# A change to a kernel

A Trainium2 kernel in Tile. Each change is traced through the code before it is run; then its result is given, and at the end why.

## The inputs

From the reference program:

~~~python
D_MODEL = 1024
BATCH = 1
SEQ = 2048
DEPTH = 1
PLE_DIM = 256
MIX_WIDTH = D_MODEL
HEAD_DIM = 64
ATT_WIDTH = MIX_WIDTH // 2
N_ATT_HEADS = ATT_WIDTH // HEAD_DIM
SG_WIDTH = MIX_WIDTH - ATT_WIDTH
N_SG_GROUPS = 8
SG_GROUP_DIM = SG_WIDTH // N_SG_GROUPS
CHUNK = 128
Q_BLOCK = 128
D_FF = 4 * D_MODEL
IN_PROJ_WIDTH = 3 * ATT_WIDTH + N_ATT_HEADS + 2 * SG_WIDTH
EPS = 1e-6
kernel_name = "hybrid_fox_gmlp_sandwich_ple"
_drawn_inputs = setup_inputs
def setup_inputs(seed: int = 0) -> dict:
    key = jax.random.key(seed)
    ks = jax.random.split(key, 24)
    n = jax.random.normal
    f32 = jnp.float32
    def gain(k, shape):
        return 1.0 + 0.05 * n(k, shape, f32)
    x = n(ks[0], (BATCH, SEQ, D_MODEL), f32)
    p = n(ks[1], (DEPTH, BATCH, SEQ, PLE_DIM), f32)
    w_in = n(ks[2], (DEPTH, D_MODEL, IN_PROJ_WIDTH), f32) * D_MODEL ** -0.5
    f_bias = (jnp.linspace(1.0, 5.0, N_ATT_HEADS, dtype=f32)[None, :]
              + 0.1 * n(ks[3], (DEPTH, N_ATT_HEADS), f32))
    sg_ln_g = gain(ks[4], (DEPTH, SG_WIDTH))
    sg_ln_b = 0.02 * n(ks[5], (DEPTH, SG_WIDTH), f32)
    sg_w = n(ks[6], (DEPTH, N_SG_GROUPS, CHUNK, CHUNK), f32) * CHUNK ** -0.5
    sg_b = 1.0 + 0.02 * n(ks[7], (DEPTH, N_SG_GROUPS, CHUNK), f32)
    att_out_g = gain(ks[8], (DEPTH, ATT_WIDTH))
    sg_out_g = gain(ks[9], (DEPTH, SG_WIDTH))
    w_out = n(ks[10], (DEPTH, MIX_WIDTH, D_MODEL), f32) * MIX_WIDTH ** -0.5
    pre_mix_g = gain(ks[11], (DEPTH, D_MODEL))
    post_mix_g = gain(ks[12], (DEPTH, D_MODEL))
    pre_ffn_g = gain(ks[13], (DEPTH, D_MODEL))
    post_ffn_g = gain(ks[14], (DEPTH, D_MODEL))
    w_ff1 = n(ks[15], (DEPTH, D_MODEL, D_FF), f32) * D_MODEL ** -0.5
    w_ff2 = n(ks[16], (DEPTH, D_FF, D_MODEL), f32) * D_FF ** -0.5
    ple_w = n(ks[17], (DEPTH, PLE_DIM, D_MODEL), f32) * PLE_DIM ** -0.5
    ple_gate_w = n(ks[18], (DEPTH, D_MODEL, D_MODEL), f32) * D_MODEL ** -0.5
    ple_gate_b = 0.02 * n(ks[19], (DEPTH, D_MODEL), f32)
    return {"x": x, "p": p, "w_in": w_in, "f_bias": f_bias,
            "sg_ln_g": sg_ln_g, "sg_ln_b": sg_ln_b, "sg_w": sg_w, "sg_b": sg_b,
            "att_out_g": att_out_g, "sg_out_g": sg_out_g, "w_out": w_out,
            "pre_mix_g": pre_mix_g, "post_mix_g": post_mix_g,
            "pre_ffn_g": pre_ffn_g, "post_ffn_g": post_ffn_g,
            "w_ff1": w_ff1, "w_ff2": w_ff2,
            "ple_w": ple_w, "ple_gate_w": ple_gate_w, "ple_gate_b": ple_gate_b}
def setup_inputs(seed=0):
    import zlib
    import numpy as np
    out = dict(_drawn_inputs(seed))
    spreads = {}
    factors = {'sg_ln_g': 25.573, 'sg_ln_b': 59.997, 'sg_b': 45.445, 'ple_gate_b': 29.08}
    for name, (base, spread) in spreads.items():
        noise = np.random.default_rng([zlib.crc32(name.encode()), seed]).standard_normal(out[name].shape)
        drawn = base * np.exp(spread * noise) if base else spread * noise
        out[name] = __import__('jax').numpy.asarray(drawn.astype(out[name].dtype))
    for name, factor in factors.items():
        out[name] = (out[name] * factor).astype(out[name].dtype)
    return out
~~~

## The kernel

This version passes the check below. Parts that the changes do not touch are left out, as marked.

~~~python
from contextlib import ExitStack
import concourse.bass as bass
import concourse.tile as tile
from concourse import mybir
from concourse.masks import make_identity
from concourse._compat import with_exitstack
F32 = mybir.dt.float32
F32R = mybir.dt.float32r
AF = mybir.ActivationFunctionType
ALU = mybir.AluOpType
AX = mybir.AxisListType
PSUM = bass.MemoryType.PSUM
DRAM = bass.MemoryType.DRAM
P = 128
S = 2048
D = 1024
H = 8
HD = 64
AW = 512
FF = 4096
PLE = 256
NT = S // P
TB = 512
NB = S // TB
KC = D // P
EPS = 1e-6
NEG = -1e30
@with_exitstack
def trunk(ctx, tc, x, p, w_in, f_bias, sg_ln_g, sg_ln_b, sg_w, sg_b, att_out_g, sg_out_g,
# ... lines 30 to 32 left out
    def pool(stack, name, bufs=1, space=None, side="left"):
        kw = {} if space is None else {"space": space}
        return stack.enter_context(tc.tile_pool(name=name, bufs=bufs, side=side, reuse_waits="tile", **kw))
    sc, ve, po, pe, sy = nc.scalar, nc.vector, nc.gpsimd, nc.tensor, nc.sync
# ... lines 37 to 39 left out
    dram = ctx.enter_context(tc.tile_pool(name="dram", bufs=1, space=DRAM))
    qS = dram.tile([H, P + 2, S], F32, name="qS")
    kS = dram.tile([H, P + 2, S], F32, name="kS")
    vS = dram.tile([H, P, NT, P], F32, name="vS")
    ysS = dram.tile([P, NT, 4, 2, P], F32, name="ysS")
    attS = dram.tile([S, AW], F32, name="attS")
    hS = dram.tile([S, D], F32, name="hS")
    yS = dram.tile([S, D], F32, name="yS")
    cS = dram.tile([KC, P, S], F32, name="cS")
    jS = dram.tile([7, 2, P, 2, 512], F32, name="jS")
    hidS = dram.tile([FF // P, P, S], F32, name="hidS")
    const = ctx.enter_context(tc.tile_pool(name="const", bufs=1))
    ident = const.tile([P, P], F32, name="ident")
    make_identity(nc, ident)
    mhalf = const.tile([P, 8], F32, name="mhalf")
    ve.memset(mhalf, -0.5)
    hr_all = const.tile([P, NT], F32, name="hr_all")
    mix_stack = ExitStack()
    const1 = mix_stack.enter_context(tc.tile_pool(name="const1", bufs=1))
    widep = mix_stack.enter_context(tc.tile_pool(name="widep", bufs=1))
    c_all = const1.tile([P, NT, H], F32, name="c_all")
    c0_all = const1.tile([P, NB, H], F32, name="c0_all")
    dmask_r = const1.tile([P, P], F32R, name="dmask")
# ... lines 63 to 66 left out
    ident_r = const1.tile([P, P], F32R, name="ident_r")
    ve.tensor_copy(ident_r, ident)
    def bcast(pool, name, v, n):
        t = pool.tile([P, n], F32, name=name)
        sy.dma_start(t, v[0].partition_broadcast(P))
        return t
    def per_part(pool, name, v, n):
        t = pool.tile([P, n], F32, name=name)
        sy.dma_start(t, v[0].rearrange("(k p) -> p k", p=P))
        return t
    def split(dst, src, hi="pool", lo="dve"):
        if hi == "pool":
            po.tensor_scalar(dst[:, 0], src, 1.0, 0.0, ALU.mult, ALU.add)
        elif hi == "act":
            sc.copy(dst[:, 0], src)
        else:
            ve.tensor_copy(dst[:, 0], src)
        e = {"dve": ve, "pool": po}[lo]
        e.tensor_tensor(dst[:, 1], src, dst[:, 0].bitcast(F32), ALU.subtract)
    def mm3(ps, l, r, first, last):
        pe.matmul(ps, l[0], r[0], start=first, stop=False)
        pe.matmul(ps, l[0], r[1], start=False, stop=False)
        pe.matmul(ps, l[1], r[0], start=False, stop=last)
    def rstd_of(pool, ss, n, width, name="rstd"):
        r = pool.tile([P, n], F32, name=name)
        ve.tensor_scalar(r, ss, 1.0 / width, EPS, ALU.mult, ALU.add)
        po.tensor_tensor(r, r, mhalf[:, :n], ALU.pow)
        return r
    def evac_split(dst, ps, scale, lo_out=None):
        sc.activation(dst[:, 0], ps, AF.Copy, scale=scale)
        ve.scalar_tensor_tensor(dst[:, 1], ps, scale, dst[:, 0].bitcast(F32), ALU.mult, ALU.subtract)
# ... lines 98 to 101 left out
    pM = pool(pmph, "pM", 2, PSUM)
    NKM = 2
    KM = [mst.tile([P, TB], F32R, name=f"KM{e}") for e in range(NKM)]
    QM = [mst.tile([P, TB], F32R, name=f"QM{e}") for e in range(2)]
# ... lines 106 to 109 left out
    def maxima(b):
        bs = slice(b * TB, (b + 1) * TB)
        def rows(h, mh):
            ps = pM.tile([P, 512], F32, name="pM")
            pe.transpose(ps[:8, :P], mh.rearrange("p a b -> p (a b)").bitcast(F32), ident)
            mr = msm.tile([8, P], F32, name="mr", bufs=1)
            sc.copy(mr, ps[:8, :P])
            for l in range(2):
                sy.dma_start(qS[h, P + l, bs].rearrange("(t i) -> t i", i=P), mr[4 * l:4 * l + 4])
        last = None
        ps = pM.tile([P, 512], F32, name="pM")
# ... lines 121 to 123 left out
        for h in range(H):
            q = QM[h % 2]
            sy.dma_start(q[:HD].bitcast(F32), qS[h, :HD, bs])
            mx = msm.tile([P, 4, 6], F32, name="mx")
            po.memset(mx, NEG)
            for c in range(b + 1):
# ... lines 130 to 133 left out
                for tt in range(4):
                    w = TB if c < b else P * (tt + 1)
                    ps = pM.tile([P, 512], F32, name="pM")
# ... lines 137 to 147 left out
            m = msm.tile([P, 4], F32, name="m")
            ve.tensor_reduce(m, mx, AX.X, ALU.max)
            ve.tensor_scalar(m, m, -1.0, c0_all[:, b, h:h + 1], ALU.mult, ALU.subtract)
            mh = msm.tile([P, 2, 4], F32R, name="mh")
# ... lines 152 to 157 left out
    def m_units(b):
        return H * (4 * (b + 1) + 1) + 1
    def put_v(b, tt, ps, st):
        evac_split(st, ps, 1.0)
        for hl in range(2):
            sy.dma_start(vS[:, :, 4 * b + tt, hl * HD:(hl + 1) * HD].rearrange("h p d -> p h d"),
                         st[:, hl].bitcast(F32).rearrange("p (h d) -> p h d", d=HD))
    class Filler:
        def __init__(self, gen, parts, ticks):
            self.gen, self.rate, self.due, self.left = gen, parts / max(1, ticks), 0.0, parts
        def tick(self):
            self.due += self.rate
            while self.due >= 1.0 and self.left:
                self.due -= 1.0
                self.left -= 1
                next(self.gen, None)
        def drain(self):
            for _ in self.gen:
                pass
    wide = [widep.tile([P, 2, 512], F32R, name=f"wide{e}") for e in range(16)]
    with ExitStack() as ph:
# ... lines 179 to 189 left out
        W_HI, W_LO = "act", "pool"
        g_pre = cst.tile([P, KC], F32, name="g_pre")
        g_sgo = cst.tile([P, 4], F32, name="g_sgo")
        fb = cst.tile([P, H], F32, name="fb")
        lng = cst.tile([P, AW], F32, name="lng")
        lnb = cst.tile([P, AW], F32, name="lnb")
        sgb = cst.tile([P, H], F32, name="sgb")
        ones = cst.tile([P, P], F32, name="ones")
        upper = cst.tile([P, P], F32, name="upper")
        sgwT = cst.tile([P, H, 2, P], F32R, name="sgwT")
        csum = cst.tile([P, NB + 1, H], F32, name="csum")
        def prep_consts():
            sy.dma_start(g_pre, pre_mix_g[0].rearrange("(k p) -> p k", p=P))
            sy.dma_start(fb, f_bias[0].partition_broadcast(P))
            sy.dma_start(g_sgo, sg_out_g[0].rearrange("(k p) -> p k", p=P))
            sy.dma_start(lng, sg_ln_g[0].partition_broadcast(P))
            sy.dma_start(lnb, sg_ln_b[0].partition_broadcast(P))
            sy.dma_start(sgb, sg_b[0].rearrange("g t -> t g"))
            ve.memset(csum[:, 0], 0.0)
            ve.memset(ones, 1.0)
            po.affine_select(out=upper, in_=ones, pattern=[[1, P]], compare_op=ALU.is_ge, fill=0.0,
                             base=0, channel_multiplier=-1)
        def prep_sgw():
            for g0 in (0, 4):
                ps = ptp.tile([P, 4, P], F32, name="tp")
                for g in range(4):
                    wn = wk.tile([P, P], F32, name="sgwn")
                    sy.dma_start(wn, sg_w[0, g0 + g])
                    po.affine_select(out=wn, in_=wn, pattern=[[-1, P]], compare_op=ALU.is_ge, fill=0.0,
                                     base=0, channel_multiplier=1)
                    pe.transpose(ps[:, g], wn, ident)
                sc.copy(sgwT[:, g0:g0 + 4, 0], ps)
                ve.tensor_tensor(sgwT[:, g0:g0 + 4, 1], ps, sgwT[:, g0:g0 + 4, 0].bitcast(F32), ALU.subtract)
        def x_load(b):
            st = {"xs": [], "ss": small.tile([P, 4, 2], F32, name="xss")}
            for tt in range(4):
                xt = xin.tile([P, D], F32, name="xt")
                r0 = b * TB + tt * P
                sy.dma_start(xt, x[r0:r0 + P])
                st["xs"].append(xt)
            return st
        def x_norm(st, parts):
            ss = st["ss"]
            for t0, t1 in parts:
                for tt in range(t0, t1):
                    for hf in range(2):
                        junk = sg1.tile([P, 512], F32, name="junk")
# ... lines 237 to 242 left out
                    ve.tensor_scalar(st["xs"][tt], st["xs"][tt], r[:, tt - t0:tt - t0 + 1], None, ALU.mult)
        def x_turn(st, b, kc, aT):
            ps = ptp.tile([P, 4, P], F32, name="tp")
            for tt in range(4):
                pe.transpose(ps[:, tt], st["xs"][tt][:, kc * P:(kc + 1) * P], ident)
            a = wide[b % 2 * KC + kc]
            evac_split(a, ps.rearrange("p a b -> p (a b)"), g_pre[:, kc:kc + 1])
            aT.append(a)
        def wgroup(c0, width, places=None):
            ts = []
            for kc in range(KC):
                raw = wrp.tile([P, 512], F32, name="wraw")
                sy.dma_start(raw[:, :width], w_in[kc * P:(kc + 1) * P, c0:c0 + width])
                t = places[kc] if places else wsp.tile([P, 2, 512], F32R, name="wsp")
                split(t[:, :, :width], raw[:, :width], hi=W_HI, lo=W_LO)
                ts.append(t)
            return ts
        GROUPS = ((2224, 344), (1880, 344), (1536, 344), (0, 512), (512, 512), (1024, 512))
        def block(b, aT, hooks, fill):
            ug = sg1.tile([P, 4, AW], F32, name="ug")
            gv = sg1.tile([P, 4, AW], F32, name="gv")
            s1 = small.tile([P, 4, 2], F32, name="s1")
            ss = small.tile([P, 4], F32, name="lnss")
            mu = small.tile([P, 4], F32, name="mu")
            zf = small.tile([P, 4, H], F32, name="zf")
            vn = sg1.tile([P, 2, 4, AW], F32R, name="vn")
            e = small.tile([P, 4, H], F32, name="lse")
            s_ = small.tile([P, 4, H], F32, name="lss")
            s2 = small.tile([P, 4, H], F32, name="lss2")
            pl = small.tile([P, 4, H], F32, name="lpl")
            car = small.tile([P, 5, H], F32, name="car")
            yss = small.tile([P, 4], F32, name="yss")
            ys = gv
            def v2_done(tt, ps):
                sc.activation(gv[:, tt, 168:], ps[:, :344], AF.Gelu_apprx_tanh, accum_out=s1[:, tt, 0:1])
            def uv_done(tt, ps):
                sc.activation(ug[:, tt, 336:], ps[:, :176], AF.Gelu_apprx_tanh)
                sc.activation(gv[:, tt, :168], ps[:, 176:344], AF.Gelu_apprx_tanh, accum_out=s1[:, tt, 1:2])
                ve.tensor_tensor(mu[:, tt:tt + 1], s1[:, tt, 0:1], s1[:, tt, 1:2], ALU.add)
                ve.tensor_scalar(mu[:, tt:tt + 1], mu[:, tt:tt + 1], -1.0 / AW, None, ALU.mult)
                ve.tensor_scalar(gv[:, tt], gv[:, tt], mu[:, tt:tt + 1], None, ALU.add)
                junk = sg1.tile([P, 512], F32, name="junk")
                sc.activation(junk, gv[:, tt], AF.Square, accum_out=ss[:, tt:tt + 1])
            def fu_done(tt, ps):
                ve.tensor_tensor(zf[:, tt], ps[:, :H], fb, ALU.add)
                sc.activation(ug[:, tt, :336], ps[:, H:344], AF.Gelu_apprx_tanh)
            def qk_done(dst, scale):
                def done(pr, ps):
                    st = stg.tile([P, 2, TB], F32R, name="stg")
                    evac_split(st, ps, scale)
                    for hl in range(2):
                        for o in range(2):
                            r0 = (hl if dst is qS else 1 - hl) * HD
                            sy.dma_start(dst[2 * pr + o, r0:r0 + HD, b * TB:(b + 1) * TB],
                                         st[o * HD:(o + 1) * HD, hl].bitcast(F32))
                return done
            def v_done(tt, ps):
                put_v(b, tt, ps, stg.tile([P, 2, TB], F32R, name="stg"))
# ... lines 301 to 319 left out
            def run_sum():
                ps = pmx.tile([P, 512], F32, name="pmx")
                pe.matmul(ps[:, :32], upper, pl.rearrange("p a h -> p (a h)"), start=True, stop=False)
                pe.matmul(ps[:, :32], ones, car[:, 0:4].rearrange("p a h -> p (a h)"), start=False, stop=True)
                ve.tensor_copy(c_all[:, 4 * b:4 * b + 4].rearrange("p a h -> p (a h)"), ps[:, :32])
            def turn_sum():
                ps = pmx.tile([P, 512], F32, name="pmx")
                for tt in range(4):
                    pe.transpose(ps[:H, tt * P:(tt + 1) * P], c_all[:, 4 * b + tt], ident)
                cT = small.tile([H, 2, TB], F32R, name="cT", bufs=1)
                evac_split(cT, ps[:H], -1.0)
                sy.dma_start(kS[:, P:, b * TB:(b + 1) * TB], cT.bitcast(F32))
            def layer_norm():
                r = rstd_of(small, ss, 4, AW, "lnr")
                for tt in range(4):
                    ve.scalar_tensor_tensor(gv[:, tt], gv[:, tt], r[:, tt:tt + 1], lng, ALU.mult, ALU.mult)
                    ve.tensor_tensor(gv[:, tt], gv[:, tt], lnb, ALU.add)
                    split(vn[:, :, tt], gv[:, tt])
            def mix(g2):
                ps = pmx.tile([P, 512], F32, name="pmx")
                for gg in range(2):
                    g = 2 * g2 + gg
                    gs = slice(g * HD, (g + 1) * HD)
                    o = ps[:, gg * 256:(gg + 1) * 256].rearrange("p (a d) -> p a d", d=HD)
                    mm3(o, (sgwT[:, g, 0], sgwT[:, g, 1]), (vn[:, 0, :, gs], vn[:, 1, :, gs]), True, True)
                    ve.scalar_tensor_tensor(ys[:, :, gs], o, sgb[:, g:g + 1], ug[:, :, gs], ALU.add, ALU.mult)
            def y_norm():
                for tt in range(4):
                    junk = sg1.tile([P, 512], F32, name="junk")
                    sc.activation(junk, ys[:, tt], AF.Square, accum_out=yss[:, tt:tt + 1])
                r = rstd_of(small, yss, 4, AW, "yr")
                for tt in range(4):
                    ve.tensor_scalar(ys[:, tt], ys[:, tt], r[:, tt:tt + 1], None, ALU.mult)
            def y_turn(fc):
                ps = ptp.tile([P, 4, P], F32, name="tp")
                for tt in range(4):
                    pe.transpose(ps[:, tt], ys[:, tt, fc * P:(fc + 1) * P], ident)
                st = stg.tile([P, 2, TB], F32R, name="stg")
                evac_split(st, ps.rearrange("p a b -> p (a b)"), g_sgo[:, fc:fc + 1])
                for hl in range(2):
                    sy.dma_start(ysS[:, 4 * b:4 * b + 4, fc, hl], st[:, hl].bitcast(F32).rearrange("p (t i) -> p t i", i=P))
# ... lines 361 to 368 left out
            for gi, (c0, width) in enumerate(GROUPS):
                if gi == 5 and b == NB - 1:
                    break
                for n in range(4):
                    ps = pacc.tile([P, 512], F32, name="pacc")
# ... lines 374 to 394 left out
        for kc in range(KC):
# ... lines 396 to 419 left out
    yp = pool(ph, "yp")
    wsm = pool(ph, "wsm", 2)
    pT = pool(ph, "pT", 1, PSUM)
    pW = pool(ph, "pW", 1, PSUM)
    acs = pool(aph, "acs", side="right")
    small = pool(aph, "small2", 2, side="right")
    pp = pool(aph, "pp", 5, side="right")
    accp = pool(aph, "accp", 2, side="right")
    pS = pool(aph, "pS", 2, PSUM, side="right")
# ... lines 429 to 431 left out
    KCOLS = 2 * S
    NQ = 3
    KA = acs.tile([P, KCOLS], F32R, name="KA")
    KS = acs.tile([P, KCOLS], F32R, name="KS")
    V = acs.tile([P, KCOLS // P, P], F32R, name="V")
    QB = [acs.tile([P, TB], F32R, name=f"QB{e}") for e in range(NQ)]
    QS = [acs.tile([P, TB], F32R, name=f"QS{e}") for e in range(NQ)]
    w_o = [wide[2 * kc:2 * kc + 2] for kc in range(KC)]
    def pad_q(e):
        po.memset(QB[e][HD:].bitcast(F32), 0.0)
    def pad_k(c):
        cs = slice(c * TB, (c + 1) * TB)
        po.memset(KA[HD:, cs].bitcast(F32), 0.0)
        po.memset(KA[HD:HD + 2, cs].bitcast(F32), 1.0)
# ... lines 446 to 449 left out
    def load_wo(n):
        kc, hs = n // 2, slice(n % 2 * 512, (n % 2 + 1) * 512)
        raw = yp.tile([P, 512], F32, name="xt2", bufs=2)
        sy.dma_start(raw, w_out[kc * P:(kc + 1) * P, hs])
        split(w_o[kc][n % 2], raw)
    blk = {}
    def bias_of(b):
        if b in blk:
            return blk[b]
        n = 4 * (b + 1)
        bias = small.tile([P, NT, H], F32, name="bias", bufs=2)
        ve.scalar_tensor_tensor(bias[:, :n], c_all[:, :n], -1.0,
                                c0_all[:, b].unsqueeze(1).broadcast_to([P, n, H]), ALU.mult, ALU.add)
        blk[b] = bias
        return blk[b]
    heads = [(b, h) for h in range(H) for b in range(2)] + [(b, h) for b in range(2, NB) for h in range(H)]
    def slot(k):
        b, h = heads[k]
        n = TB * (b + 1)
        return h % 4 * 2 * TB if b < 2 else KCOLS - n if b == 2 and h % 2 else (h % (KCOLS // n)) * n
    def qset(k):
        return k % NQ
    def load_kv(k):
        b, h = heads[k]
        n0, n = TB if b == 1 else 0, TB * (b + 1)
        k0, k1 = slot(k) + n0, slot(k) + n
        sy.dma_start(KS[:, k0:k1].bitcast(F32), kS[h, :P, n0:n])
        sy.dma_start(KA[:HD, k0:k1].bitcast(F32), kS[h, HD:P, n0:n])
        sy.dma_start(V[:, k0 // P:k1 // P].bitcast(F32), vS[h, :, n0 // P:n // P])
    def load_q(k):
        b, h = heads[k]
        bs = slice(b * TB, (b + 1) * TB)
        e = qset(k)
        sy.dma_start(QS[e][:HD].bitcast(F32), qS[h, :HD, bs])
        sy.dma_start(QS[e][HD:].bitcast(F32), qS[h, :HD, bs])
        sy.dma_start(QB[e][:HD + 2].bitcast(F32), qS[h, HD:, bs])
    accs, outs = {}, {}
    HI_DVE = ((), (), (), (1, 4, 7, 10))
    SUM_DVE = ((), (), (), (2, 5, 8, 11))
    LO_POOL = ((), (), (), ())
    def scores(k, j):
# ... lines 491 to 493 left out
        off = max(0, j - 4 * b) * P
        js = slice(k0 + j * P, k0 + (j + 1) * P)
        ps = pS.tile([P, 512], F32, name="pS")
        pe.matmul(ps[:, off:], KS[:, js], QS[e][:, off:], start=True, stop=False)
        diag = j >= 4 * b
        by_pe = diag and b < MASKB
        pe.matmul(ps[:, off:], KA[:, js], QB[e][:, off:], start=False, stop=not by_pe)
        if by_pe:
            pe.matmul(ps[:, off:off + P], dmask_r, ident_r, start=False, stop=True)
        if j == 0:
            accs[k] = accp.tile([P, TB], F32, name="acc")
        acc = accs[k]
        pr = acc if j == 0 else pp.tile([P, TB], F32, name="pr")
        sc.activation(pr[:, off:], ps[:, off:], AF.Exp, bias=bias_of(b)[:, j, h:h + 1])
        if diag and not by_pe:
            po.affine_select(out=pr[:, off:off + P], in_=pr[:, off:off + P], pattern=[[1, P]],
                             compare_op=ALU.is_ge, fill=0.0, base=0, channel_multiplier=-1)
        hl = pp.tile([P, 2, TB], F32R, name="hl")
        if j % 12 in HI_DVE[b]:
            ve.tensor_copy(hl[:, 0, off:], pr[:, off:])
        else:
            sc.copy(hl[:, 0, off:], pr[:, off:])
        (po if j % 12 in LO_POOL[b] else ve).tensor_tensor(hl[:, 1, off:], pr[:, off:], hl[:, 0, off:].bitcast(F32),
                                                       ALU.subtract)
# ... lines 518 to 520 left out
    def weigh(k, j, hl):
        b, h = heads[k]
        nj = 4 * (b + 1)
        off = max(0, j - 4 * b) * P
        if j == 0:
            outs[k] = pO.tile([P, 512], F32, name="pO")
        o = outs[k]
        vj = V[:, slot(k) // P + j]
        pe.matmul(o[:, off:], vj, hl[:, 0, off:], start=j == 0, stop=False)
        pe.matmul(o[:, off:], vj, hl[:, 1, off:], start=False, stop=j == nj - 1)
    def finish(k):
        b, h = heads[k]
        os = accp.tile([P, TB], F32, name="os", bufs=1)
        sc.copy(os, outs.pop(k))
        acc = accs.pop(k)
        yield
        lt = pT.tile([P, 4, P], F32, name="pT")
        for tt in range(4):
            pe.transpose(lt[:, tt], acc[:, tt * P:(tt + 1) * P], ident)
        l = small.tile([P, 4], F32, name="l")
# ... lines 541 to 543 left out
        yt = pT.tile([P, 4, P], F32, name="pT")
        for tt in range(4):
            pe.transpose(yt[:, tt], os[:, tt * P:(tt + 1) * P], ident)
        lo = small.tile([P, 4, HD], F32, name="ylo", bufs=1)
        sc.copy(lo, yt[:, :, HD:])
        ve.tensor_tensor(lo, yt[:, :, :HD], lo, ALU.add)
        yo = small.tile([P, 4, HD], F32, name="yo")
# ... lines 551 to 553 left out
    def project(b):
        def load(tt):
            r0 = b * TB + tt * P
            yn = yp.tile([P, AW], F32, name="yn", bufs=2)
            sy.dma_start(yn, attS[r0:r0 + P])
            ss = wsm.tile([P, 1], F32, name="ass")
            junk = yp.tile([P, AW], F32, name="yjunk")
            sc.activation(junk, yn, AF.Square, accum_out=ss)
            r = rstd_of(wsm, ss, 1, AW, "ar")
            ve.scalar_tensor_tensor(yn, yn, r, g_att, ALU.mult, ALU.mult)
            return yn
        yn = load(0)
        yield
        nb = 0
        for tt in range(4):
            r0 = b * TB + tt * P
            ys_t = yp.tile([P, 4, 2, P], F32R, name="ysT")
            sy.dma_start(ys_t.bitcast(F32), ysS[:, r0 // P])
            ps = pT.tile([P, 4, P], F32, name="pT")
            for fc in range(4):
# ... lines 574 to 576 left out
            ya_t = yp.tile([P, 2, 4, P], F32R, name="yaT", bufs=2)
            evac_split(ya_t, ps, 1.0)
            yT = [(ya_t[:, 0, fc], ya_t[:, 1, fc]) for fc in range(4)] + [(ys_t[:, fc, 0], ys_t[:, fc, 1]) for fc in range(4)]
            yield
            ss2 = wsm.tile([P, 2], F32, name="zss")
            hss = wsm.tile([P, 2], F32, name="hss")
            zs, xs = [], []
            for hf in range(2):
                hs = slice(hf * 512, (hf + 1) * 512)
                xt = yp.tile([P, 512], F32, name="xt2", bufs=2)
                sy.dma_start(xt, x[r0:r0 + P, hs])
                xs.append(xt)
                z = yp.tile([P, 512], F32, name="z2", bufs=2)
                zs.append(z)
                if pm_free and nb % 3:
                    ps = pM.tile([P, 512], F32, name="pM")
                else:
                    ps = pW.tile([P, 512], F32, name="pW")
                nb += 1
                for n, kc in enumerate((4, 5, 6, 7, 3, 2, 0, 1)):
                    mm3(ps, yT[kc], (w_o[kc][hf][:, 0], w_o[kc][hf][:, 1]),
                        n == 0, n == KC - 1)
                    yield
                sc.copy(z, ps)
                junk = yp.tile([P, AW], F32, name="yjunk")
                sc.activation(junk, z, AF.Square, accum_out=ss2[:, hf:hf + 1])
            ve.tensor_tensor(ss2[:, 0:1], ss2[:, 0:1], ss2[:, 1:2], ALU.add)
            r = rstd_of(wsm, ss2[:, 0:1], 1, D, "zr")
            for hf in range(2):
                hs = slice(hf * 512, (hf + 1) * 512)
                ve.scalar_tensor_tensor(zs[hf], zs[hf], r, g_post[:, hs], ALU.mult, ALU.mult)
                ve.tensor_tensor(zs[hf], zs[hf], xs[hf], ALU.add)
                sy.dma_start(hS[r0:r0 + P, hs], zs[hf])
                junk = yp.tile([P, AW], F32, name="yjunk")
                sc.activation(junk, zs[hf], AF.Square, accum_out=hss[:, hf:hf + 1])
            ve.tensor_tensor(hss[:, 0:1], hss[:, 0:1], hss[:, 1:2], ALU.add)
            hr = hr_all[:, r0 // P:r0 // P + 1]
            ve.tensor_scalar(hr, hss[:, 0:1], 1.0 / D, EPS, ALU.mult, ALU.add)
            po.tensor_tensor(hr, hr, mhalf[:, :1], ALU.pow)
            yield
    MASKB = 4
    LA = 4
    NPROJ = 1 + 4 * 18
    P2PARTS = 110
    LVSTEPS = 54
# ... lines 622 to 625 left out
    late = None
    pm_free = False
    kv_next = q_next = 0
    def fetch(k):
        nonlocal kv_next, q_next
        while q_next < len(heads) and q_next <= k + NQ - 1:
            load_q(q_next)
            if q_next < 2:
# ... lines 634 to 636 left out
        while kv_next < len(heads):
            b = heads[kv_next][0]
            if kv_next > (k + 6 if b < 2 else k + 1) and not (kv_next == 2 * H and k >= 2 * H - 4):
                break
            load_kv(kv_next)
            kv_next += 1
    class Spread:
        def __init__(self, *gens):
            self.gens, self.due = list(gens), 0.0
        def tick(self, rate):
            self.due += rate
            while self.due >= 1.0 and self.gens:
                if next(self.gens[0], "end") == "end":
                    self.gens.pop(0)
                else:
                    self.due -= 1.0
        def drain(self):
            while self.gens:
                for _ in self.gens.pop(0):
                    pass
    def late_v():
        for tt in range(4):
            ps = pW.tile([P, 512], F32, name="pW")
            ts = slice(tt * P, (tt + 1) * P)
            for kc in range(KC):
                a, w = wide[KC + kc], wide[kc]
                mm3(ps, (a[:, 0, ts], a[:, 1, ts]), (w[:, 0], w[:, 1]), kc == 0, kc == KC - 1)
                yield
            put_v(NB - 1, tt, ps, pp.tile([P, 2, TB], F32R, name="hl"))
            yield
            yield
    lv = Spread(late_v())
    mx3 = Spread(maxima(NB - 1))
    proj = Spread()
    n3 = m_units(NB - 1)
    rates = {0: (M3PART * n3 / 96, 0), 1: (M3PART * n3 / 96, 0), 2: ((1 - M3PART) * n3 / 94, P2PARTS / 96),
             3: (0, (3 * NPROJ - P2PARTS) / 120)}
    ahead = 0
    WO = {i: n for i, n in zip(range(56, 104, 3), (8, 9, 10, 11, 12, 13, 14, 15, 6, 7, 4, 5, 0, 1, 2, 3))}
    for i, (k, j) in enumerate(steps):
        b, h = heads[k]
        if j == 0:
            fetch(k)
        if b == 3 and not pm_free:
            mx3.drain()
            pm_free = True
        mx3.tick(rates[b][0])
        if b < 2:
# ... lines 685 to 691 left out
        if late is not None and (j in (0, 1, 3) if b == 0 else j == 1 or j >= 3):
            bb, hh = heads[late[0]]
            if next(late[1], "end") == "end":
                late = None
                if hh == H - 1:
                    proj.gens.append(project(bb))
        if j == nstep[k] - 1:
            if late is not None:
# ... lines 700 to 702 left out
                if hh == H - 1:
                    proj.gens.append(project(bb))
            late = (k, finish(k))
        proj.tick(rates[b][1])
    for _ in late[1]:
# ... lines 708 to 711 left out
    TF = 1024
    FCH = 256
    TMP = 3
    BSHORT = False
    NF = FF // FCH
    KH = KC // 2
    NBF = S // TF
# ... lines 719 to 727 left out
    pf1 = pool(fps, "pf1", 3, PSUM, side="right")
    g_pf = per_part(fsm, "g_pf", pre_ffn_g, KC)
    v_t = fsm.tile([P, 512], F32, name="v")
    x_t = fsm.tile([P, 512], F32, name="x")
    ws = fsm.tile([P, 2, 2, P], F32, name="ws")
    px = [w1q.tile([P, 4, P], F32, name=f"px{e}") for e in range(3)]
    def w1_places(pl):
        all = pl.tile([P, 3, KC, P], F32, name="w1raw")
        raw = [all[:, e] for e in range(3)]
        wp = [pl.tile([P, 2, 512], F32R, name=f"w1p{e}") for e in range(2)]
        return all, raw, wp, [w[:, e].rearrange("p (h k c) -> p h k c", h=2, k=2) for w in wp for e in range(2)]
    _, w1raw, _, w1p = w1_places(w1q)
    B = [[None] * KH for _ in range(8)]
    for k in range(2):
        for m in range(1, 8):
            B[m][k] = cta.tile([P, 2, 512], F32R, name=f"B{m}_{k}")
    Bn = [row[:] for row in B]
    def halves_of(dst, src, hi, lo):
        if hi == "act":
            sc.copy(dst[:, 0], src)
        else:
            (po if hi == "pool" else ve).tensor_scalar(dst[:, 0], src, 1.0, 0.0, ALU.mult, ALU.add)
        (po if lo == "pool" else ve).tensor_tensor(dst[:, 1], src, dst[:, 0].bitcast(F32), ALU.subtract)
    nps = 0
    pf2 = None
    def new_ps():
        nonlocal nps
        nps += 1
        if pf2 is None or nps % 8 < 3:
            return pf1.tile([P, 512], F32, name="pf1")
        return pf2.tile([P, 512], F32, name="pf2")
    def new_tmp():
        return tmp.tile([P, 512], F32, name="tmp")
    def normed(hx, kc, g):
        t0 = g * 4
        sy.dma_start(hx, hS[t0 * P:(t0 + 4) * P, kc * P:(kc + 1) * P].rearrange("(a p) c -> p a c", p=P))
        po.tensor_tensor(hx, hx, hr_all[:, t0:t0 + 4].unsqueeze(2).broadcast_to([P, 4, P]), ALU.mult)
    def turned(hx):
        ps = new_ps()
        for a in range(4):
            pe.transpose(ps[:, a * P:(a + 1) * P], hx[:, a], ident)
        return ps
    def turn(kc, g, hx):
        normed(hx, kc, g)
        yield
        ps = turned(hx)
        hx = hx.rearrange("p a b -> p (a b)")
        sc.activation(hx, ps, AF.Copy, scale=g_pf[:, kc:kc + 1])
        sy.dma_start(cS[kc, :, g * 512:(g + 1) * 512], hx)
        yield
    def join(k, place, raws):
        for e, (jh, l) in enumerate(((0, 0), (1, 1), (1, 0), (0, 1))):
            sy.dma_start(raws[e], cS[KH * jh + k, :, l * 512:(l + 1) * 512])
        ra, rd, rc, rb = raws
        halves_of(B[2][k], ra, "pool", "dve")
        halves_of(B[5][k], rd, "act", "dve")
        for m, x, y, op, e in ((1, ra, rd, ALU.add, po), (4, rc, ra, ALU.subtract, ve), (3, rb, rd, ALU.subtract, ve),
                               (7, rc, rd, ALU.add, po), (6, ra, rb, ALU.add, po)):
            t = place()
            e.tensor_tensor(t, x, y, op)
            halves_of(B[m][k], t, "act", "dve")
    def join_now(k, b, place, done, ra, rd, h1, h2):
        for n, (hx, dst, jh, l) in enumerate(((h1, ra, 0, 0), (h2, rd, 1, 1), (h1, None, 1, 0), (h2, None, 0, 1))):
            kc = KH * jh + k
            g = g_pf[:, kc:kc + 1]
# ... lines 793 to 795 left out
            if n < 2:
                sc.activation(dst, ps, AF.Copy, scale=g)
                m = 2 + 3 * n
                halves_of(place(m), dst, "pool", "dve")
                done(m)
                if n == 1:
                    t = new_tmp()
                    po.tensor_tensor(t, ra, rd, ALU.add)
                    halves_of(place(1), t, "act", "dve")
                    done(1)
            else:
                for m, r, op in ((4, ra, ALU.subtract), (7, rd, ALU.add)) if n == 2 else ((3, rd, ALU.subtract), (6, ra, ALU.add)):
                    t = new_tmp()
                    ve.scalar_tensor_tensor(t, ps, g, r, ALU.mult, op)
                    halves_of(place(m), t, "act", "dve")
                    done(m)
            yield
    flat = [t.rearrange("p a b -> p (a b)") for t in px]
    def prep_first():
        pa = w1raw[0].rearrange("p k f -> p (k f)")
        pb = w1raw[1].rearrange("p k f -> p (k f)")
        v4, x4 = (t.rearrange("p (a b) -> p a b", b=P) for t in (v_t, x_t))
        n = 0
        for k in range(2):
            now = join_now(k, 0, lambda m: B[m][k], lambda m: None, pa[:, :512], pa[:, 512:], v4, x4)
            for g in range(2):
                for kc in (2 + k, 6 + k):
# ... lines 823 to 826 left out
    def prep_next():
        for k in (3, 2, 1, 0):
            def place(m):
                return Bn[m][k % 2 if Bn[m][1] is not None else 0]
            def done(m):
                if k > 1:
                    sy.dma_start(jS[m - 1, k - 2], place(m).bitcast(F32))
            yield from join_now(k, 1, place, done, flat[0], flat[1], px[2], px[2])
    pfill = Filler(prep_first(), 16, NPROJ - 10)
    for n, _ in enumerate(project(NB - 1)):
        pfill.tick()
    pfill.drain()
    ph.close()
    pmph.close()
    mix_stack.close()
    fl = ExitStack()
    ctb = pool(fl, "ctb")
    jts = ExitStack()
    jt = pool(jts, "jt")
    pf2 = pool(fps, "pf2", 5, PSUM)
    for k in range(2, KH):
        for m in range(1, 8):
            B[m][k] = Bn[m][k] = ctb.tile([P, 2, 512], F32R, name=f"B{m}_{k}")
    def A(c, j):
        return c, slice(KH * j, KH * (j + 1))
    terms = ((2, A(1, 0), A(1, 1), ALU.add), (5, A(0, 0), A(0, 1), ALU.add), (1, A(0, 0), A(1, 1), ALU.add),
             (4, A(1, 1), None, None), (3, A(0, 0), None, None),
             (7, A(0, 1), A(1, 1), ALU.subtract), (6, A(1, 0), A(0, 0), ALU.subtract))
    NU = NBF * NF
    run = []
    for u in range(NU):
        if u % NF == 0:
            run += [(u, n, q) for q in range(2) for n in range(7)]
        else:
            run += [(u, n, q) for n in range(7) for q in range(2)]
    raws, nraw, nleft = {}, 0, 0
    lefts = {}
    def load_w1(u, c):
        nonlocal nraw
        t = w1raw[nraw % 3]
        nraw += 1
        f0 = u % NF * FCH + c * P
        sy.dma_start(t, w_ff1[:, f0:f0 + P].rearrange("(k p) f -> p k f", p=P))
        raws[u, c] = t
    def left(i):
        nonlocal nleft
        u, n, q = run[i]
        for c in (1, 0):
            if (u, c) not in raws:
                load_w1(u, c)
        if i % 14 == 0 and u + 1 < NU:
            load_w1(u + 1, 1)
        _, x, y, op = terms[n]
        x, y = (z and raws[u, z[0]][:, z[1]][:, 2 * q:2 * q + 2] for z in (x, y))
        w = w1p[nleft % 4]
        nleft += 1
# ... lines 883 to 887 left out
        lefts[i] = w
        if i % 14 == 13 and u + 1 < NU:
            load_w1(u + 1, 0)
    def square(u, c, th, src):
        r = new_tmp()
        if isinstance(src, tuple):
            ve.tensor_tensor(r, src[0], src[1], ALU.add)
            src = r
        sc.activation(r, src, AF.Relu)
        sc.activation(r, r, AF.Square)
        t0 = u // NF * TF + th * 512
        sy.dma_start(hidS[u % NF * 2 + c, :, t0:t0 + 512], r)
    pss = {}
    def ff1(i, Bk):
        u, n, q = run[i]
        m = terms[n][0]
        if q == 0:
            pss[m] = new_ps()
        ps = pss[m]
        w = lefts.pop(i)
        for k in (2 * q, 2 * q + 1):
            b = Bk[m][k]
            mm3(ps, (w[:, 0, k % 2], w[:, 1, k % 2]), (b[:, 0], b[:, 1]), k == 0, k == KH - 1)
        if q == 0:
            return
        if m == 2:
            sc.copy(x_t, ps)
        elif m == 5:
            ve.tensor_tensor(v_t, ps, x_t, ALU.add)
# ... lines 917 to 922 left out
        elif m == 3:
            t = new_tmp()
            sc.copy(t, ps)
            f = pss[5]
            ve.tensor_tensor(f, f, t, ALU.add)
            square(u, 0, 1, f)
# ... lines 929 to 931 left out
        else:
            square(u, 1, 1, (ps, v_t))
    for k in range(2, KH):
        pl = [jt.tile([P, 512], F32, name=f"j{k}_{e}") for e in range(9)]
        free = pl[4:]
        join(k, lambda: free.pop(0), pl[:4])
    jts.close()
    ctc = pool(fl, "ctc")
    for k in range(2):
        for m in range(1, 8):
            Bn[m][k] = None if BSHORT and (m, k) == (6, 1) else ctc.tile([P, 2, 512], F32R, name=f"C{m}_{k}")
    NU2 = FF // 1024
    order = (5, 3, 1, 6, 7, 4, 2)
    lterm = {1: ("A00", "A11", ALU.add), 2: ("A10", "A11", ALU.add), 3: ("A00",), 4: ("A11",), 5: ("A00", "A01", ALU.add),
             6: ("A10", "A00", ALU.subtract), 7: ("A01", "A11", ALU.subtract)}
    rterm = {1: ("B00", "B11", ALU.add), 2: ("B00",), 3: ("B01", "B11", ALU.subtract), 4: ("B10", "B00", ALU.subtract),
             5: ("B11",), 6: ("B00", "B01", ALU.add), 7: ("B10", "B11", ALU.add)}
    after = {6: ("A00", "B01"), 7: ("A01", "B11"), 4: ("B10",), 2: ("A11", "B00", "A10")}
    steps2 = [(b, u, m, k) for b in range(NBF) for u in range(NU2) for m in order for k in range(4)]
    raw2, LT, RT, ops2 = {}, [], [], {}
    def load_raw(name, b, u):
        i, j = int(name[1]), int(name[2])
        if name[0] == "A":
            t0 = b * TF + i * 512
            c0 = 8 * u + 4 * j
            sy.dma_start(raw2[name], hidS[c0:c0 + 4, :, t0:t0 + 512].rearrange("c p t -> p c t"))
        else:
            r0 = u * 1024 + i * 512
            sy.dma_start(raw2[name], w_ff2[r0:r0 + 512, j * 512:(j + 1) * 512].rearrange("(c p) d -> p c d", p=P))
    sums = [x_t, v_t, ws.rearrange("p a k c -> p (a k c)")]
    nsum = 0
    SUMS = (lambda m, k, l: m in (1, 6, 7) and k == (1 if l else 3), lambda m, k, l: m in (1, 6, 7) and k == (1 if l else 3))
    def combos(i):
        nonlocal nsum
        b, u, m, k = steps2[i]
        lr = []
        for ring, term in ((LT, lterm[m]), (RT, rterm[m])):
# ... lines 969 to 976 left out
            halves_of(dst, src, "act", "dve")
            lr.append(dst)
        ops2[i] = lr
        if k == 3 and (b, u) != (NBF - 1, NU2 - 1):
            for name in after.get(m, ()):
                load_raw(name, *((b, u + 1) if u + 1 < NU2 else (b + 1, 0)))
    def ff2_done(b, u, m, ps):
        am = acc[m]
        for tt in range(4):
            if u == 0:
                sc.copy(am[tt], ps[tt])
            else:
                ve.tensor_tensor(am[tt], ps[tt], am[tt], ALU.add)
        if u < NU2 - 1:
            return
        def comb(d, s, op, e, tt):
            e.tensor_tensor(acc[d][tt], acc[d][tt], acc[s][tt], op)
        for tt in range(4):
            if m == 6:
                def f(tt=tt):
                    comb(6, 1, ALU.add, ve, tt)
                    comb(1, 5, ALU.subtract, po, tt)
                    comb(6, 3, ALU.add, po, tt)
                    comb(3, 5, ALU.add, ve, tt)
            elif m == 7:
                def f(tt=tt):
                    comb(7, 1, ALU.add, po, tt)
            elif m == 4:
                def f(tt=tt):
                    comb(7, 4, ALU.add, ve, tt)
            elif m == 2:
                def f(tt=tt):
                    comb(4, 2, ALU.add, po, tt)
                    comb(6, 2, ALU.subtract, ve, tt)
                    post(b, 1, tt, acc[4][tt], acc[6][tt])
            else:
                break
            tail.append(f)
        if m == 2:
            tail[-4:-4] = [lambda tt=tt: post(b, 0, tt, acc[7][tt], acc[3][tt]) for tt in range(4)]
    def post(b, th, tt, lo, hi):
        r0 = b * TF + th * 512 + tt * P
        ss = small.tile([P, 2], F32, name="fss")
        for hf, a in enumerate((lo, hi)):
            sc.activation(acc[1][tt], a, AF.Square, accum_out=ss[:, hf:hf + 1])
        ve.tensor_tensor(ss[:, 0:1], ss[:, 0:1], ss[:, 1:2], ALU.add)
        r = rstd_of(small, ss[:, 0:1], 1, D, "fr")
        for hf, a in enumerate((lo, hi)):
            hs = slice(hf * 512, (hf + 1) * 512)
            ve.scalar_tensor_tensor(a, a, r, g_qf[:, hs], ALU.mult, ALU.mult)
            sy.dma_start(yS[r0:r0 + P, hs], a)
    nl = 0
    fill = Filler(prep_next(), 32, 13 * 14)
    for i, (u, n, q) in enumerate(run):
# ... lines 1031 to 1037 left out
        if i == (NF + 2) * 14:
# ... lines 1039 to 1044 left out
            for name in ("A00", "A01", "B11"):
                raw2[name] = lrp.tile([P, 4, 512], F32, name=name)
            w1all, w1raw, w1x, w1p = w1_places(w1q)
            LT += [lrq.tile([P, 2, 512], F32R, name=f"L{e}") for e in range(4)]
            RT += [lrq.tile([P, 2, 512], F32R, name=f"R{e}") for e in range(4)]
# ... lines 1050 to 1063 left out
    accp = pool(fl, "accp3")
# ... lines 1065 to 1070 left out
    acc = {m: [accp.tile([P, 512], F32, name=f"acc{m}_{tt}") for tt in range(4)] for m in order}
    LT += [w1x[0], lrx.tile([P, 2, 512], F32R, name="L5")]
    RT += [w1x[1], lrx.tile([P, 2, 512], F32R, name="R5")]
    for name in ("B01", "A11", "B00", "A10", "B10"):
        if name == "B01":
            raw2[name] = w1all.rearrange("p a k f -> p (a k f)")[:, :2048].rearrange("p (k d) -> p k d", k=4)
        else:
            raw2[name] = (rwb if name == "B10" else rwa).tile([P, 4, 512], F32, name=name)
        load_raw(name, 0, 0)
    wple = [[gcs.tile([P, 2, 512], F32R, name=f"wp{hf}{kc}") for kc in range(2)] for hf in range(2)]
    sums += [gcs.tile([P, 512], F32, name="sum")]
    pTs = gcs.tile([P, 2, 2, 2, P], F32R, name="pT4")
# ... lines 1083 to 1087 left out
    def load_wide(dst, src):
        nonlocal nst
        raw = stage[nst % 4] if nst >= 4 else new_tmp()
        nst += 1
        sy.dma_start(raw, src)
        halves_of(dst, raw, "act" if nst % 2 else "pool", "dve")
    def load_h(t):
        ht = raw2[("A00", "A01")[t // 2 % 2]][:, t % 2 * 2:t % 2 * 2 + 2].rearrange("p a b -> p (a b)")
        sy.dma_start(ht, hS[t * P:(t + 1) * P])
        for hf in range(2):
            hs = slice(hf * 512, (hf + 1) * 512)
            y = new_tmp()
            sy.dma_start(y, yS[t * P:(t + 1) * P, hs])
            ve.tensor_tensor(ht[:, hs], ht[:, hs], y, ALU.add)
        hts[t] = ht
    def turn_p(t):
        pt = acc[5][0][:, t % 2 * PLE:(t % 2 + 1) * PLE]
        sy.dma_start(pt, p[t * P:(t + 1) * P])
        ps = new_ps().rearrange("p (a b) -> p a b", b=P)
        for kc in range(2):
            pe.transpose(ps[:, kc], pt[:, kc * P:(kc + 1) * P], ident)
        evac_split(pTs[:, t % 2], ps[:, :2], 1.0)
    def turn_h(t):
        for g in range(2):
            ps = new_ps().rearrange("p (a b) -> p a b", b=P)
            for kk in range(4):
                kc = 4 * g + kk
                pe.transpose(ps[:, kk], hts[t][:, kc * P:(kc + 1) * P], ident)
            evac_split(hT[2 * (t % 2) + g].rearrange("p h (k c) -> p h k c", k=4), ps, 1.0)
    def gate(t):
        pT = pTs[:, t % 2]
        for hf in range(2):
# ... lines 1120 to 1137 left out
    def wg_in(dsts):
        for dst in dsts:
            n = len(wgt[0]) + len(wgt[1])
            hf, kc = n // KC, n % KC
            load_wide(dst, ple_gate_w[kc * P:(kc + 1) * P, hf * 512:(hf + 1) * 512])
            wgt[hf].append(dst)
# ... lines 1144 to 1146 left out
    for i, (b, u, m, k) in enumerate(steps2):
# ... lines 1148 to 1159 left out
        L, R = ops2.pop(i)
        for tt in range(4):
# ... lines 1162 to 1170 left out
        if i == last - 5:
            rws.close()
            hTp = pool(fr, "hTp", side="right")
            hT += [hTp.tile([P, 2, 512], F32R, name=f"hT{e}") for e in range(2)]
            rws2.close()
            wgp = pool(fr, "wgp", side="right")
            wg_in([wgp.tile([P, 2, 512], F32R, name=f"wg{e}") for e in range(6)])
# ... lines 1178 to 1191 left out
        for _ in range(2):
# ... lines 1193 to 1196 left out
_INS = ["x", "p", "w_in", "f_bias", "sg_ln_g", "sg_ln_b", "sg_w", "sg_b", "att_out_g", "sg_out_g",
        "w_out", "pre_mix_g", "post_mix_g", "pre_ffn_g", "post_ffn_g", "w_ff1", "w_ff2",
        "ple_w", "ple_gate_w", "ple_gate_b"]
def kernel(**inputs):
# ... lines 1201 to 1205 left out
    for name in _INS:
        a = _np.ascontiguousarray(inputs[name])
        arrays[f"in_{name}_dram"] = a
        args.append(nc.dram_tensor(f"in_{name}_dram", a.shape, mybir.dt.from_np(a.dtype), kind="ExternalInput").ap())
    args.append(nc.dram_tensor("out_0_dram", (1, S, D), F32, kind="ExternalOutput").ap())
# ... lines 1211 to 1215 left out
~~~

## The check

Each version is built for the chip and then run in the instruction-level simulator with its race detector on. The run must end, and the outputs must be finite and agree with the reference within bounds. A version can fail by a data race, a semaphore race, a deadlock, NaN or inf, wrong values, a read of memory that it has not written, or a refusal by the build. The simulator fills memory that was never written with NaN and refuses most reads of bytes that still belong to an earlier tile. Tile gives a tile its slot at its first write; tiles of one tag take their slots in the order in which the code first writes them, while other ready work may be reordered; a deadlock over slots is found when the kernel is built. The race detector takes semaphore waits and drains, with what follows from them, as order. Queue order serves between TensorE's matmuls and transposes, except in the row-tile case below; on another engine it does not order a compute instruction's write after an earlier compute instruction's read, whatever the distance. It also counts as data races, when nothing orders them, two engines on one PSUM bank and 32-partition quadrant, reads included; two matmuls from different row tiles of one tiling mode into one bank and quadrant; and two Pool instructions in which different Q7 cores both read or both write the same 16 partitions, the cores being counted from each operand's start partition. A wait on an engine's compute instruction covers its earlier compute instructions. Most reads of SBUF or PSUM bytes last written under another tensor's name are refused, padding included.

## Change 1, to the kernel above

~~~diff
--- before.py
+++ after.py
@@ -564,7 +564,7 @@
             return yn
         yn = load(0)
         yield
-        nb = 0
+        nb = 2 * (b == NB - 1)
         for tt in range(4):
             r0 = b * TB + tt * P
             ys_t = yp.tile([P, 4, 2, P], F32R, name="ysT")
@@ -580,26 +580,27 @@
             yield
             ss2 = wsm.tile([P, 2], F32, name="zss")
             hss = wsm.tile([P, 2], F32, name="hss")
-            zs, xs = [], []
+            zs, xs, pss = [], [], []
             for hf in range(2):
-                hs = slice(hf * 512, (hf + 1) * 512)
                 xt = yp.tile([P, 512], F32, name="xt2", bufs=2)
-                sy.dma_start(xt, x[r0:r0 + P, hs])
+                sy.dma_start(xt, x[r0:r0 + P, hf * 512:(hf + 1) * 512])
                 xs.append(xt)
-                z = yp.tile([P, 512], F32, name="z2", bufs=2)
-                zs.append(z)
-                if pm_free and nb % 3:
-                    ps = pM.tile([P, 512], F32, name="pM")
-                else:
-                    ps = pW.tile([P, 512], F32, name="pW")
+                zs.append(yp.tile([P, 512], F32, name="z2", bufs=2))
+                ps = (pM if pm_free and nb % 3 else pW).tile([P, 512], F32, name="pM" if pm_free and nb % 3 else "pW")
+                pss.append(ps)
                 nb += 1
-                for n, kc in enumerate((4, 5, 6, 7, 3, 2, 0, 1)):
-                    mm3(ps, yT[kc], (w_o[kc][hf][:, 0], w_o[kc][hf][:, 1]),
-                        n == 0, n == KC - 1)
+            if b == NB - 1 and tt == 0:
+                order = ((0, (4, 5, 6, 7)), (1, (4, 5, 6, 7)), (0, (3, 2, 0, 1)), (1, (3, 2, 0, 1)))
+            else:
+                order = ((0, (4, 5, 6, 7, 3, 2, 0, 1)), (1, (4, 5, 6, 7, 3, 2, 0, 1)))
+            for hf, kcs in order:
+                for kc in kcs:
+                    mm3(pss[hf], yT[kc], (w_o[kc][hf][:, 0], w_o[kc][hf][:, 1]), kc == 4, kc == 1)
                     yield
-                sc.copy(z, ps)
-                junk = yp.tile([P, AW], F32, name="yjunk")
-                sc.activation(junk, z, AF.Square, accum_out=ss2[:, hf:hf + 1])
+                if kcs[-1] == 1:
+                    sc.copy(zs[hf], pss[hf])
+                    junk = yp.tile([P, AW], F32, name="yjunk")
+                    sc.activation(junk, zs[hf], AF.Square, accum_out=ss2[:, hf:hf + 1])
             ve.tensor_tensor(ss2[:, 0:1], ss2[:, 0:1], ss2[:, 1:2], ALU.add)
             r = rstd_of(wsm, ss2[:, 0:1], 1, D, "zr")
             for hf in range(2):
@@ -775,9 +776,10 @@
         sc.activation(hx, ps, AF.Copy, scale=g_pf[:, kc:kc + 1])
         sy.dma_start(cS[kc, :, g * 512:(g + 1) * 512], hx)
         yield
-    def join(k, place, raws):
+    def join_load(k, raws):
         for e, (jh, l) in enumerate(((0, 0), (1, 1), (1, 0), (0, 1))):
             sy.dma_start(raws[e], cS[KH * jh + k, :, l * 512:(l + 1) * 512])
+    def join(k, place, raws):
         ra, rd, rc, rb = raws
         halves_of(B[2][k], ra, "pool", "dve")
         halves_of(B[5][k], rd, "act", "dve")
@@ -836,6 +838,8 @@
     for n, _ in enumerate(project(NB - 1)):
         pfill.tick()
     pfill.drain()
+    jraw = [flat[e] for e in range(3)] + [w1raw[2].rearrange("p k f -> p (k f)")[:, :512]]
+    join_load(2, jraw)
     ph.close()
     pmph.close()
     mix_stack.close()
@@ -932,9 +936,11 @@
         else:
             square(u, 1, 1, (ps, v_t))
     for k in range(2, KH):
-        pl = [jt.tile([P, 512], F32, name=f"j{k}_{e}") for e in range(9)]
-        free = pl[4:]
-        join(k, lambda: free.pop(0), pl[:4])
+        pl = [jt.tile([P, 512], F32, name=f"j{k}_{e}") for e in range(9 if k == 3 else 5)]
+        if k == 3:
+            jraw = pl[5:]
+            join_load(k, jraw)
+        join(k, lambda: pl.pop(0), jraw)
     jts.close()
     ctc = pool(fl, "ctc")
     for k in range(2):
~~~

### Trace

1. The diff, in order.
- `nb = 2 * (b == NB - 1)`: changes which of `pM` and `pW` each half of `project(3)` uses.
- `project`: both halves' `xt` loads (tag `xt2`, bufs=2), both `z2` tiles and both PSUM handles now come before any matmul of the row tile. The matmul order for b=3, tt=0 is interleaved over two groups. The copy and Square are guarded by `kcs[-1] == 1`.
- `join_load` is split out of `join`.
- After `pfill.drain()`: `jraw` = three `flat` views plus 512 columns of `w1raw[2]`, filled from `cS` for k=2.
- Join loop: 5 `jt` tiles for k=2 and 9 for k=3. `place` pops from `pl`.

2. `nb` and banks. With b=3 and `pm_free` True, nb runs 2..9, giving (pM,pW), (pM,pM), (pW,pM), (pM,pW). With nb=0..7 and `pm_free` the pairs are (pW,pM), (pM,pW), (pM,pM), (pW,pM). No pair has two `pW` tiles, and `pM` has bufs 2. In b=2, where `pm_free` is False, both handles are `pW` with bufs=1. Does that block? The order there is hf=0 complete, then `sc.copy(zs[hf], pss[hf])`, then hf=1. The second tile's first write is written after the first tile's last read, and slots go at first write, so this wait can be met.

3. Accumulation flags. `kc == 4` begins both kcs lists and `kc == 1` ends both, so start and stop each occur once per half. For b=3, tt=0 the order is (0: 4,5,6,7), (1: 4,5,6,7), (0: 3,2,0,1), (1: 3,2,0,1). Two groups are open at once. The Trainium skill page on PSUM says a `first_mm` clears bits for its whole bank and written quadrants. Here the groups are in a pM tile and a pW tile, so in different banks, and neither clears the other. The guard `kcs[-1] == 1` is false for the first two entries and true for the last two, so the copies follow complete sums. Yields per row tile stay at 1+16+1 = 18, which matches `NPROJ = 1 + 4 * 18`.

4. Names. `pss` and `order` inside `project` are local, so the later `pss = {}` and FF2 `order` are untouched.

5. Tag `xt2`, bufs=2. Who else writes this tag? `load_wo`: `raw = yp.tile([P, 512], F32, name="xt2", bufs=2)`. Can a `load_wo` fall between the loads of `xs` and their release? The schedule is `WO = {i: n for i, n in zip(range(56, 104, 3), (8, ..., 0, 1, 2, 3))}`. The sixteen values of i are 56, 59, ..., 98, 101, so i=92→0, 95→1, 98→2, 101→3. Blocks 0 and 1 take 8·4 + 8·8 = 96 steps, agreeing with the divisor 96 in `rates`, so b=2 begins at i=96. Two loads, at 98 and 101, fall inside b=2. The call line is left out, but these pieces are the only printed source of w_out data for `w_o[1]`, and the keys give their steps.

6. When does `project(0)` run? (0, 7) is k=14. Its `finish` is worked off during k=15, whose last step is i=95, and `proj.gens.append(project(bb))` follows. Rates for b 0 and 1 are 0, so `due` is 0 at i=96. For b=2 the rate is 110/96 = 1.146.
- i=96: due 1.146, one part: up to the yield after `load(0)`.
- i=97: due 1.29, one part: tt=0 up to the yield after `evac_split(ya_t, ...)`.
- i=98: due 1.44, one part: the `xt` loads and matmul group 1 of hf=0.
- i=99: due 1.58, group 2. i=100: due 1.73, group 3. i=101: due 1.88, group 4.

7. Before the change, at i=101 only xs[0] of tt=0 had been written. The `raw` of `load_wo(3)` took the other slot, was split and released it, and xs[1] came at the start of hf=1, after group 8. After the change, the part at i=98 writes xs[0] and xs[1], so the tag's write order is: raw(n=2), xs[0], xs[1], raw(n=3). If the left-out call stood after `proj.tick` in the step, raw(2) would also come behind both, which is worse.

8. What frees a slot for raw(n=3)? It needs xs[0] or xs[1] released. Their only readers are `ve.tensor_tensor(zs[hf], zs[hf], xs[hf], ALU.add)`. Each follows `ve.scalar_tensor_tensor(zs[hf], zs[hf], r, ...)`, where r comes from `ss2[:, 0:1]` plus `ss2[:, 1:2]`. The second column comes from the Square over `zs[1]`, copied from `pss[1]`, whose last group is `mm3(pss[1], yT[1], (w_o[1][1][:, 0], w_o[1][1][:, 1]), ...)`.

9. What writes `w_o[1][1]`? `load_wo(3)`: kc = 3 // 2 = 1, index 3 % 2 = 1, so `split(w_o[1][1], raw)`. It is written at i=101, while the hf=1, kc=1 group is the 16th part of tt=0, traced well after i=101. The matmul therefore truly depends on that split. The chain is: raw(3)'s DMA waits for xs[0]; xs[0] waits for ss2; ss2 waits for the matmul on `w_o[1][1]`; that matmul waits for the split of raw(3).

10. Can reordering escape it? First writes of one tag keep code order, so raw(3) cannot pass xs[0] and xs[1]. Both of those hold until ss2 is complete, so releasing either one needs the same chain. An extra slot does not exist, as every tile of the tag has `bufs=2`. The cycle holds on every schedule.

11. Sensitivity of the timing. The cycle needs raw(3) after xs[1] and before the matmul that uses it. The margin is three steps (98 to 101) on one side and about twelve parts on the other. An off-by-one step in the left-out `steps` lines leaves it in place.

12. `join_load`. `cS` is complete after `pfill.drain()`, and DRAM tile dependencies order the loads after its stores. `flat` and `w1raw[2]` lie in `w1q`, which is still used later for `w1raw` and `px` and is not closed by `ph.close()`. `jraw[3]` is [P, 512] and matches the `cS` slice. `join(2)` reads them under the same tile names before the first `load_w1`, and the `load_w1` that writes `w1raw[2]` would wait for the reads by tile tracking. This closes.

13. Join loop. `join` calls `place()` five times. For k=2, `pl` has five tiles. For k=3, `jraw = pl[5:]` copies the last four, and the pops take tiles 0 to 4. No tile has two roles, and the pool shrinks by four tiles of 2 KiB.

14. Weighing. The PSUM interleave and the moved loads close. The hoisted `xt2` loads, together with `load_wo(3)` at i=101, form a slot cycle that no schedule avoids, and it would be found at build time, before any numeric result. The forecast is a deadlock. The remaining doubt is the left-out call to `load_wo`.

Verdict before the run: it deadlocks (chance of passing: 6 in 100).

### Result

The version deadlocked.

~~~text
DeadlockException: Deadlock detected!
Tile xt2_8153 (needed by I-8154, InstDMACopy from kernel.py::453) is waiting for a slot of tag 'xt2' (without tag= or offset=, a tile's tag is its name) of pool 'yp' (bufs=2); all of that tag's slots are held by xt2_8074, xt2_8078.
Tile ysT_8822 (needed by I-8823, InstDMACopy from kernel.py::571) is waiting for a slot of tag 'ysT' (without tag= or offset=, a tile's tag is its name) of pool 'yp' (bufs=1); all of that tag's slots are held by ysT_8441.
Tile pW_8483 (needed by I-8488, InstMatmult from kernel.py::87) is waiting for a slot of tag 'pW' (without tag= or offset=, a tile's tag is its name) of pool 'pW' (bufs=1); all of that tag's slots are held by pW_8081.
Tile yn_9585 (needed by I-9586, InstDMACopy from kernel.py::558) is waiting for a slot of tag 'yn' (without tag= or offset=, a tile's tag is its name) of pool 'yp' (bufs=2); all of that tag's slots are held by yn_8448, yn_8829.
Tile acc_9076 (needed by I-9077, InstActivation from kernel.py::507) is waiting for a slot of tag 'acc' (without tag= or offset=, a tile's tag is its name) of pool 'accp' (bufs=2); all of that tag's slots are held by acc_8516, acc_8781.
Tile os_9216 (needed by I-9217, InstTensorCopy from kernel.py::534) is waiting for a slot of tag 'os' (without tag= or offset=, a tile's tag is its name) of pool 'accp' (bufs=1); all of that tag's slots are held by os_8927.
Tile pS_9255 (needed by I-9256, InstMatmult from kernel.py::497) is waiting for a slot of tag 'pS' (without tag= or offset=, a tile's tag is its name) of pool 'pS' (bufs=2); all of that tag's slots are held by pS_9073, pS_9234.
Tile pr_9237 (needed by I-9238, InstActivation from kernel.py::507) is waiting for a slot of tag 'pr' (without tag= or offset=, a tile's tag is its name) of pool 'pp' (bufs=5); all of that tag's slots are held by pr_9093, pr_9119, pr_9140, pr_9163, pr_9208.
[cut]
~~~

## Trying a fix

Steps 5 to 10 found this fault: xt2_8153, wanted by I-8154 at line 453, is the `raw` of `load_wo`, and xt2_8074 and xt2_8078 are the hoisted `xs` pair of one row tile. The repair must put the second half's first write of `xt2` behind `load_wo(3)` again.

~~~diff
--- before.py
+++ after.py
@@ -583,7 +583,4 @@
             zs, xs, pss = [], [], []
             for hf in range(2):
-                xt = yp.tile([P, 512], F32, name="xt2", bufs=2)
-                sy.dma_start(xt, x[r0:r0 + P, hf * 512:(hf + 1) * 512])
-                xs.append(xt)
                 zs.append(yp.tile([P, 512], F32, name="z2", bufs=2))
                 ps = (pM if pm_free and nb % 3 else pW).tile([P, 512], F32, name="pM" if pm_free and nb % 3 else "pW")
@@ -595,4 +592,8 @@
                 order = ((0, (4, 5, 6, 7, 3, 2, 0, 1)), (1, (4, 5, 6, 7, 3, 2, 0, 1)))
             for hf, kcs in order:
+                if kcs[0] == 4:
+                    xt = yp.tile([P, 512], F32, name="xt2", bufs=2)
+                    sy.dma_start(xt, x[r0:r0 + P, hf * 512:(hf + 1) * 512])
+                    xs.append(xt)
                 for kc in kcs:
                     mm3(pss[hf], yT[kc], (w_o[kc][hf][:, 0], w_o[kc][hf][:, 1]), kc == 4, kc == 1)
~~~

`kcs[0] == 4` holds once per half, so `xs` keeps two entries in order. In `project(0)` the second load now comes after eight groups, behind step 101; `raw` then needs only the slot of the earlier `raw`, which its split frees. The interleaved row tile runs when all of `w_o` is loaded. Hoisted `z2` and PSUM handles take slots only at first write. The remaining risk is a fault in the `join_load` part, which the build had not reached. Chance of passing: 87 in 100.

The patched version passed the check.

The run confirms that the two edits cure the cycle and that the `join_load` part passes the check; the patched version was not run on a chip. It gives up the load of `xs[1]` ahead of all matmuls; only in the first row tile of `project(3)` does that load still come earlier than in the kernel above, after four groups instead of eight. "The repair must put the second half's first write of `xt2` behind `load_wo(3)` again" is too strong: a third `xt2` slot or a tag of its own for `raw` would also break the cycle, if the pool has room. An earlier `load_wo(3)` would meet the sentence without moving the loads of `xs`. The step numbers rest on left-out lines.

## Why change 1 failed

The rule is Tile's, as the check states it: a tile gets its slot at its first write, and tiles of one tag are first written in code order. Before the change, `xt` was loaded inside the `hf` loop, so the second half's write of `xt2` came only after the first half's eight groups, and the `raw` that feeds `w_o[1][1]` stood ahead of it.

On a chip. The build stops while the instructions are being ordered, so no program exists and nothing reaches a chip.

The trace in hindsight. Steps 5 to 10 decided it: the `WO` schedule, the rate 110/96, the order of writes in `xt2`, the chain back to `w_o[1][1]` and the lack of a third slot. One count in step 9 is false: the hf=1, kc=1 group is the 16th matmul group but the 17th part of tt=0, because the part that ends at the yield after `evac_split(ya_t, ps, 1.0)` comes first. The conclusion does not depend on it.

Steps 5, 6, 7 and 11 rested on the left-out `load_wo` call, the `steps` list and parts of `finish`. The message settles that a `load_wo` copy waits behind two `xt2` tiles; that it is the one for n=3, and that its call stands before `proj.tick`, stays likely. The patched version keeps the `nb`, accumulation-flag and `join_load` edits of steps 2, 3, 12 and 13, so the check accepts them.

To carry over. When a load is hoisted ahead of the work that releases it, list every other writer of its tag, in helpers too, and check whether one falls between the hoisted writes and their release and feeds the work that must finish first.
